# A change to a kernel

A Trainium2 kernel in Tile. Each change is traced through the code before it is run; then its result is given, and at the end why.

## The inputs

From the reference program:

~~~python
D_MODEL = 1024
BATCH = 1
SEQ = 256
DEPTH = 2
BRANCH_WIDTH = 512
N_BRANCHES = 3
SWA_Q_HEADS = 8
SWA_KV_HEADS = 2
SWA_GROUP = SWA_Q_HEADS // SWA_KV_HEADS
SWA_HEAD_DIM = BRANCH_WIDTH // SWA_Q_HEADS
WINDOW = 128
N_BUCKETS = 32
MAX_DISTANCE = 128
CONV_CHANNELS = BRANCH_WIDTH
CONV_WIDTH = 31
MLA_HEADS = 8
MLA_Q_RANK = 256
MLA_KV_RANK = 128
MLA_NOPE_DIM = 64
MLA_ROPE_DIM = 32
MLA_V_DIM = BRANCH_WIDTH // MLA_HEADS
ROPE_THETA = 10000.0
Q_BLOCK = 128
D_FF = 4 * D_MODEL
EPS = 1e-6
NEG_INF = -1e30
IN_SPLIT_SIZES = (
    SWA_Q_HEADS * SWA_HEAD_DIM,
    SWA_KV_HEADS * SWA_HEAD_DIM,
    SWA_KV_HEADS * SWA_HEAD_DIM,
    2 * CONV_CHANNELS,
    MLA_Q_RANK,
    MLA_KV_RANK,
    MLA_ROPE_DIM,
    N_BRANCHES * D_MODEL,
)
IN_COLS = sum(IN_SPLIT_SIZES)
IN_SPLIT_POINTS = tuple(sum(IN_SPLIT_SIZES[: i + 1]) for i in range(len(IN_SPLIT_SIZES) - 1))
GRID_W = 64
CTX_LEN = 256
RET_HEADS = 4
RET_DK = 128
RET_DV = 128
RET_CHUNK = 128
NA_HEADS = 8
def setup_inputs(seed=0):
    out = dict(first_inputs(seed))
    for name, value in second_inputs(seed + 1).items():
        if name != "x":
            out[name + "_2"] = value
    return out
def setup_inputs(seed=0):
    import zlib
    import numpy as np
    out = dict(_drawn_inputs(seed))
    spreads = {}
    factors = {'swa_sinks': 7.705,
     'g_q_norm': 8.0,
     'g_kv_norm': 4.817,
     'b_dw': 2.871,
     'b_conv_ln': 5.753,
     'ctx_2': 3.421,
     'b_mod_2': 5.042,
     'ab_log_decay_2': 28.64,
     'ab_rpb_2': 64.0,
     'pool_scale_2': 5.812,
     'moe_b_r1_2': 40.706,
     'moe_b_r2_2': 46.406}
    for name, (base, spread) in spreads.items():
        noise = np.random.default_rng([zlib.crc32(name.encode()), seed]).standard_normal(out[name].shape)
        drawn = base * np.exp(spread * noise) if base else spread * noise
        out[name] = jnp.asarray(drawn.astype(out[name].dtype))
    for name, factor in factors.items():
        out[name] = (out[name] * factor).astype(out[name].dtype)
    return out
~~~

## The kernel

This version passes the check below. Parts that the changes do not touch are left out, as marked.

~~~python
import math
from contextlib import ExitStack
import numpy as np
import concourse.bass as bass
import concourse.tile as tile
from concourse import mybir
F32 = mybir.dt.float32
F32R = mybir.dt.float32r
BF16 = mybir.dt.bfloat16
U32 = mybir.dt.uint32
I32 = mybir.dt.int32
AF = mybir.ActivationFunctionType
# ... lines 13 to 20 left out
def _rope_cols():
    half = 16
    freqs = np.exp(np.float32(-math.log(10000.0)) * np.arange(half, dtype=np.float32) / np.float32(half))
# ... lines 24 to 52 left out
def pack(items):
    off, parts, o = {}, [], 0
    for n, a in items:
# ... lines 56 to 58 left out
        parts.append(a.astype(np.float32) if a.dtype != np.float32 else a)
# ... lines 60 to 113 left out
def pool_bands():
    s = np.arange(256)[:, None]
    bands = []
    for w in (2, 4, 8, 16):
        lo, hi, r = pool_counts(w)
        m = np.where((s >= lo) & (s < hi), r, 0.0) - (s == np.arange(256))
        bands.append(np.stack([m[:128, :136], m[128:, 120:]]))
# ... lines 121 to 227 left out
class K:
# ... lines 229 to 234 left out
    def pool(self, st, name, bufs=1, **kw):
# ... lines 236 to 254 left out
        nc.tensor.matmul(ps, wh, xh, start=start, stop=False, skip_group_check=True)
        nc.tensor.matmul(ps, wh, xl, start=False, stop=False, skip_group_check=True)
        nc.tensor.matmul(ps, wl, xh, start=False, stop=stop, skip_group_check=True)
    def mmt(self):
        return self.pmm.tile([128, 2, 256], F32, name="mm")
# ... lines 260 to 323 left out
    def s256(self, name, bufs=1):
# ... lines 325 to 352 left out
    def a4(self, name, tag, bufs, shape=(128, 4, 256), dt=F32):
# ... lines 354 to 385 left out
    def t5_bias(self):
# ... lines 387 to 415 left out
        for i in range(3):
# ... lines 417 to 423 left out
            parts.append(bd.rearrange("p g h -> p (g h)"))
# ... lines 425 to 460 left out
        ps = self.smt()
# ... lines 462 to 496 left out
        ps = self.smt()
# ... lines 498 to 509 left out
        ps = self.proj([t["wcq"][l]], xg, blocks=2, width=256, kh=8)[0]
# ... lines 511 to 513 left out
        for b, ps in enumerate(banks):
# ... lines 515 to 575 left out
        live = set(range(len(gens)))
# ... lines 577 to 584 left out
    def attend(self, qk, nkeys, scale, bias, sink, pv):
# ... lines 586 to 589 left out
        for g in range(2):
# ... lines 591 to 615 left out
            for kt in range(nkeys // 128):
# ... lines 617 to 621 left out
                sbs.append(sb)
# ... lines 623 to 625 left out
    def swa(self, l, qT, kT, vr):
        nc, P = self.nc, self.P
        yh, yl = self.ytile("yah"), self.ytile("yal")
        sink = P("sink")[:, l * 8:l * 8 + 8]
        for blk in range(2):
# ... lines 631 to 643 left out
            self.split_to(yps.rearrange("p (a b) -> p a b", a=4), hi=yh[:, :, sl], lo=yl[:, :, sl])
            yield
        return yh, yl
# ... lines 647 to 655 left out
        ps = self.smt()
# ... lines 657 to 693 left out
    def mla(self, l):
        nc, C = self.nc, self.C
        qf, kf, vr = self.qf, self.kf, self.vr
        yh, yl = self.ytile("ych"), self.ytile("ycl")
        for blk in range(2):
# ... lines 699 to 711 left out
            self.split_to(yps, hi=yh[:, :, sl], lo=yl[:, :, sl])
            yield
        return yh, yl
# ... lines 715 to 729 left out
    def conv_tail(self, l, acc):
        nc, P = self.nc, self.P
        ps = self.smt()
# ... lines 733 to 739 left out
        ps = self.smt()
# ... lines 741 to 752 left out
        yh, yl = self.ytile("ybh"), self.ytile("ybl")
        self.split_to(acc, 0.5, hi=yh, lo=yl)
        return yh, yl
    def mlp(self, l):
# ... lines 757 to 770 left out
        def down(g, h):
            for half in range(2):
                src = t["wdn"][l, g * 512:(g + 1) * 512, :].rearrange("(p j) c -> p j c", j=4)[:, 2 * half:2 * half + 2, :]
                wh, wl = self.load_w(src.rearrange("p j c -> p (j c)"))
                for jj in range(2):
                    j = half * 2 + jj
# ... lines 777 to 781 left out
        ps = self.mmt()
# ... lines 783 to 902 left out
        for b, ps in enumerate(self.rows_proj(src(0), x)):
            nc.vector.tensor_copy(kc[:, b, :], ps)
        for b, ps in enumerate(self.rows_proj(src(1), x)):
# ... lines 906 to 925 left out
        for b, ps in enumerate(self.proj(src(2), x)):
            nc.vector.tensor_copy(self.nkc[:, 2 * b:2 * b + 2, :], ps)
        self.nvc = self.pbn.tile([128, 2, 512], F32, name="nvc")
        for b, ps in enumerate(self.rows_proj(src(3), x)):
# ... lines 930 to 933 left out
        for b, ps in enumerate(banks):
# ... lines 935 to 950 left out
        for b, ps in enumerate(self.proj(src(6), x)):
            nc.vector.tensor_copy(nqT[:, 2 * b:2 * b + 2, :], ps)
        nkT = self.n4("nkT")
        for b, ps in enumerate(self.proj(src(2), x)):
            nc.vector.tensor_copy(nkT[:, 2 * b:2 * b + 2, :], ps)
        nv = self.n4("nv", (128, 2, 512))
        for b, ps in enumerate(self.rows_proj(src(3), x)):
# ... lines 958 to 1010 left out
        ps = self.smt()
# ... lines 1012 to 1016 left out
        ps = self.smt()
# ... lines 1018 to 1020 left out
        ps = self.smt()
# ... lines 1022 to 1056 left out
    def state(self, i, j, mu, r, ps, order=(0, 1, 2, 3)):
# ... lines 1058 to 1076 left out
    def na(self, nqT, nkT, nv):
        nc = self.nc
        yt = lambda n: self.pby.tile([128, 4, 256], F32R, name=n, tag="nay")
        yh, yl = yt("nah"), yt("nal")
# ... lines 1081 to 1100 left out
        def back(u):
# ... lines 1102 to 1105 left out
            P = Ps.pop(u)
# ... lines 1107 to 1115 left out
            if h == 7:
                sl = slice(blk * 128, (blk + 1) * 128)
                self.split_to(yps[blk], hi=yh[:, :, sl], lo=yl[:, :, sl])
# ... lines 1119 to 1125 left out
        return yh, yl
    def retention(self, rq, rk, rv, rg):
# ... lines 1128 to 1142 left out
        def back(h):
            att, qd = parts.pop(h)
# ... lines 1145 to 1173 left out
        yh, yl = (self.pby.tile([128, 4, 256], F32R, name=n, tag="rty") for n in ("rth", "rtl"))
        for b in range(2):
# ... lines 1176 to 1179 left out
            self.split_to(ps, hi=yh[:, :, sl], lo=yl[:, :, sl])
        return yh, yl
# ... lines 1182 to 1194 left out
    def pool_mixer(self):
# ... lines 1196 to 1205 left out
        def window(g):
# ... lines 1207 to 1212 left out
            zs[g] = self.hdp.tile([128, 2, 256], F32, name="plz", tag="hT" if g % 2 else "hd")
# ... lines 1214 to 1232 left out
    def moe(self, l, halves=(0, 1)):
# ... lines 1234 to 1248 left out
        psl = self.smt()
        for b in range(2):
            nc.tensor.transpose(psl[:, b * 40:b * 40 + 40], lT[:, b * 128:(b + 1) * 128], self.ident[0:40, 0:40])
        rc, lgt, nr = self.rc[l], sm("lgt", 40), sm("nr", 40)
        for b in range(2):
            V.tensor_scalar(nr[:, b], rc[:, 0], nm[:, b:b + 1], None, op0=ALU.mult)
            V.tensor_add(nr[:, b], nr[:, b], rc[:, 1])
        for b in range(2):
            V.scalar_tensor_tensor(lgt[:, b], psl[:, b * 40:b * 40 + 40], r[:, b:b + 1], nr[:, b], op0=ALU.mult, op1=ALU.add)
        tr = self.trp.tile([128, 2, 1024], F32, name="tr")
        for c in halves:
            for b in range(2):
                nc.scalar.activation(tr[:, b].rearrange("p (k a) -> p k a", k=8)[:, :, c * 64:(c + 1) * 64],
                                     banks[b][c].rearrange("p (a k) -> p k a", k=8), AF.Identity, bias=nm[:, b:b + 1],
                                     scale=r[:, b:b + 1])
        def top(x, n, name):
            m8, i8, ix = sm(name + "m", 8), sm(name + "i", 8, U32), sm(name + "x", n)
            for b in range(2):
                V.max(m8[:, b], x[:, b])
                V.max_index(i8[:, b], m8[:, b], x[:, b])
            V.tensor_copy(ix, i8[:, :, 0:n])
            return m8, ix
        gm, gi = top(lgt[:, :, 0:8], 1, "g")
        off, le = sm("off", 4), sm("le", 32)
        for b in range(2):
            V.tensor_scalar(off[:, b], iota[:, 0:4], gi[:, b], -1.0e38, op0=ALU.not_equal, op1=ALU.mult)
        for b in range(2):
            V.tensor_tensor(le[:, b].rearrange("p (g e) -> p g e", g=4), lgt[:, b, 8:40].rearrange("p (g e) -> p g e", g=4),
                            off[:, b, :, None].to_broadcast([128, 4, 8]), op=ALU.add)
        em, ei = top(le, 2, "e")
        A, o2 = sm("selA", 32, BF16), sm("o2", 32)
        for b in range(2):
            V.tensor_scalar(o2[:, b], iota[:, 0:32], ei[:, b, 1:2], None, op0=ALU.is_equal)
        for b in range(2):
            V.scalar_tensor_tensor(A[:, b], iota[:, 0:32], ei[:, b, 0:1], o2[:, b], op0=ALU.is_equal, op1=ALU.add)
        ps = self.smt()
        nc.tensor.matmul(ps[:, 0:64], self.trib, A.rearrange("p b e -> p (b e)"), start=True, stop=False, skip_group_check=True)
        nc.tensor.matmul(ps[:, 32:64], self.oneb, A[:, 0], start=False, stop=True, skip_group_check=True)
        pos = sm("pos", 32)
        V.tensor_scalar(pos, A, -1.0, 1000.0, op0=ALU.add, op1=ALU.mult)
        V.tensor_add(pos, pos, ps[:, 0:64].rearrange("p (b e) -> p b e", b=2))
        dms = [None] * 16
        def dispatch(p):
            d = self.dmp.tile([128, 2, 2, 64], F32, name="Dm")
            V.tensor_tensor(d, CC("iota")[:, None, None, 0:64].to_broadcast([128, 2, 2, 64]),
                            pos[:, :, 2 * p:2 * p + 2, None].to_broadcast([128, 2, 2, 64]), op=ALU.is_equal)
            dms[p] = d.rearrange("p b e s -> p b (e s)")
        xsel, sct, wsl = [None] * 16, [None] * 16, [None] * 16
        def gather(p):
            dispatch(p)
            xsel[p] = self.xsp.tile([128, 8, 128], F32, name="xs")
        def gather_half(p, h):
            ps = self.pmod.tile([128, 4, 128], F32, name="mod") if h else self.mmt().rearrange("p a b -> p (a b)").rearrange(
                "p (k s) -> p k s", k=4)
            for k in range(4):
                kk = h * 4 + k
                for b in range(2):
                    nc.tensor.matmul(ps[:, k, :], tr[:, b, kk * 128:(kk + 1) * 128], dms[p][:, b], start=(b == 0),
                                     stop=(b == 1))
            ab = self.mod2[l]
            for k in range(4):
                kk = h * 4 + k
                if k % 2:
                    nc.scalar.activation(xsel[p][:, kk, :], ps[:, k, :], AF.Identity, bias=ab[:, 1, kk:kk + 1],
                                         scale=ab[:, 0, kk:kk + 1])
                else:
                    V.tensor_scalar(xsel[p][:, kk, :], ps[:, k, :], ab[:, 0, kk:kk + 1], ab[:, 1, kk:kk + 1], op0=ALU.mult,
                                    op1=ALU.add)
        def scatter(p):
            d = dms[p]
            ps = self.pmod.tile([128, 2, 256], F32, name="mod")
            for b in range(2):
                nc.tensor.transpose(ps[:, 0, b * 128:(b + 1) * 128], d[:, b], self.ident)
            for b in range(2):
                nc.tensor.matmul(ps[:, 1, 0:2], d[:, b], comb[:, b, 2 * p:2 * p + 2], start=(b == 0), stop=(b == 1),
                                 skip_group_check=True)
            s = self.scp.tile([128, 256], F32R, name="sct")
            w = self.scp.tile([128, 1], F32, name="wsl")
            V.tensor_copy(s, ps[:, 0, :])
            V.tensor_copy(w[0:64], ps[0:64, 1, 0:1])
# ... lines 1329 to 1334 stand in the diff
            for j in range(2):
                ps = flat(self.mmt())
                for k in range(8):
                    for e in range(2):
                        mm = nc.tensor.matmul(ps[e * 64:(e + 1) * 64, :], x[:, k, e * 64:(e + 1) * 64],
                                         wts[l, p][j][e][k // 4][:, (k % 4) * 512:(k % 4 + 1) * 512], start=(k == 0),
# ... lines 1341 to 1346 stand in the diff
            hd = self.hdp.tile([128, 512], F32, name="hd")
            nc.scalar.activation(th, g, AF.Tanh, scale=0.5)
            V.scalar_tensor_tensor(th, th, 1.0, g, op0=ALU.add, op1=ALU.mult)
            V.scalar_tensor_tensor(hd.rearrange("p (k a) -> p a k", k=4), th.rearrange("p (a k) -> p a k", k=4), 0.5,
                                   u.rearrange("p (a k) -> p a k", k=4), op0=ALU.mult, op1=ALU.mult)
            return hd
        gather(0)
        gather_half(0, 0)
        gather_half(0, 1)
        hd = gateup(0)
        ge, gs, w1, w2 = sm("ge", 4), sm("gs", 1), sm("w1", 1), sm("w2", 1)
        V.tensor_sub(ge, lgt[:, :, 0:4], bc(gm[:, :, 0:1], 4))
        nc.scalar.activation(ge, ge, AF.Exp)
        V.tensor_reduce(gs, ge, axis=AX.X, op=ALU.add)
        V.reciprocal(gs, gs)
        V.tensor_sub(w2, em[:, :, 1:2], em[:, :, 0:1])
        nc.scalar.activation(w2, w2, AF.Exp)
        V.tensor_scalar(w1, w2, 1.0, None, op0=ALU.add)
        V.reciprocal(w1, w1)
        V.tensor_mul(w1, w1, gs)
        V.tensor_mul(w2, w2, w1)
        comb = sm("comb", 32)
        for b in range(2):
            V.tensor_scalar(comb[:, b], iota[:, 0:32], ei[:, b, 0:1], w1[:, b], op0=ALU.is_equal, op1=ALU.mult)
        V.tensor_mul(o2, o2, bc(w2, 32))
        V.tensor_add(comb, comb, o2)
        scatter(0)
        self.state(l, 0, mu, r, self.pmod.tile([128, 2, 256], F32, name="mod"))
        ps = self.smt()
        nc.tensor.matmul(ps[:, 0:32], self.oneb, A[:, 0], start=True, stop=False)
        nc.tensor.matmul(ps[:, 0:32], self.oneb, A[:, 1], start=False, stop=True)
        ov = sm("ov", 32)
        V.scalar_tensor_tensor(ov, pos, 63.5, comb, op0=ALU.is_ge, op1=ALU.mult)
        cnt = self.sp.tile([128, 1], F32, name="cnt")
        V.tensor_reduce(cnt, ps[:, 0:32], axis=AX.X, op=ALU.max)
        cnti = self.sp.tile([128, 1], I32, name="cnti")
        V.tensor_copy(cnti, cnt)
        cnts = self.cnts = self.sp.tile([128, 32], I32, name="cnts")
        V.tensor_copy(cnts, ps[:, 0:32])
        acc = [self.smt() for _ in range(3)] + [self.pmd.tile([128, 512], F32, name="md")]
        acc = [a.rearrange("p (a b) -> p a b", a=2) for a in acc]
        def down(p, hd):
            ps = flat(self.mmt())
            for k in range(4):
                mm = nc.tensor.transpose(ps[:, k * 128:(k + 1) * 128], hd[:, k * 128:(k + 1) * 128], self.ident)
            hT = self.hdp.tile([128, 4, 128], F32, name="hT")
            nc.scalar.copy(hT.rearrange("p a b -> p (a b)"), ps)
            if p < 15:
                with tc.issue_after(mm.ins):
                    gather_half(p + 1, 1)
            for half in range(2):
                ps = flat(self.mmt())
                for k in range(4):
# ... lines 1400 to 1410 stand in the diff
                    o = acc[dd // 2][:, dd % 2, :]
                    nc.tensor.matmul(o, yh[:, cs], sct[p], start=(p == 0 and dd % 2 == 0), stop=False, skip_group_check=True)
                    nc.tensor.matmul(o, yl[:, cs], sct[p], start=False, stop=(p == 15), skip_group_check=True)
        for p in range(16):
            if p:
                hd = gateup(p)
            with tc.issue_after(self.after):
                if p:
                    scatter(p)
                if p < 15:
                    gather(p + 1)
                    gather_half(p + 1, 0)
            down(p, hd)
            if p != 5:
                self.load()
            if p == 2 and l == 0:
                self.pool_prep()
            if p == 5:
                rv = nc.values_load(cnti[0:1, 0:1], min_val=0, max_val=256)
                with tc.If(rv > 64):
                    self.overflow(l, ov, cnts, tr)
                self.load()
            if p == 14 and l == 1:
                self.gb = self.trp.tile([128, 2, 1024], F32, name="gb", tag="tr")
                nc.scalar.dma_start(self.gb, t["lnout"][None].broadcast_to([128, 2, 1024]))
        for k in range(8):
            V.scalar_tensor_tensor(self.xT[:, k, :], acc[k // 2][:, k % 2, :], m[:, 40 + k:41 + k], self.xT[:, k, :],
                                   op0=ALU.mult, op1=ALU.add)
    def load(self, n=1):
        t, nc = self.t, self.nc
        for _ in range(n):
            g = self.nload
            if g == 96:
                return
            self.nload += 1
            l, p, j = g // 48, g // 3 % 16, g % 3
            name, k = (("wg", 8), ("wu", 8), ("wdn2", 4))[j]
            if p > 1 and j == 0:
                self.rv = [nc.values_load(self.cnts[0:1, 2 * p + e:2 * p + e + 1], engines=[mybir.EngineType.SP], min_val=0,
                                          max_val=256) for e in range(2)]
            w = [[None, None], [None, None]]
            cols = j == 2 and p == 15
            for i, (e, h) in enumerate(((0, 0), (1, 0), (0, 1), (1, 1)) if cols else ((0, 0), (0, 1), (1, 0), (1, 1))):
                i += g % 4 * 4
                v = t[name][l, 2 * p + e].rearrange("(p k) c -> p k c", k=k)
                if len(self.mws) == i:
                    self.mws.append((self.mwp if i < 12 else self.mwq).tile([128, 2048], F32, name="mw", tag=f"mw{i}"))
                wt = w[e][h] = self.mws[i]
                v = v[:, :, h * 512:(h + 1) * 512] if cols else v[:, h * k // 2:(h + 1) * k // 2, :]
                nc.sync.dma_start(wt.rearrange("p (k c) -> p k c", k=4 if cols else k // 2), v,
                                  **(dict(cond=self.rv[e] > 0) if COND and p > 1 else {}))
            self.wts.setdefault((l, p), []).append(w)
    def open_mw(self):
        st = self.smw = ExitStack()
        self.mwp = self.pool(st, "mwp", 1, side="right")
        self.wts, self.mws, self.nload = {}, [], 0
    def open_c(self):
        st = self.sc = ExitStack()
        pc = self.pc = self.pool(st, "pc")
        self.CC = self.const(pc, consts_c(), "cc", "cC", self.nc.gpsimd)
        self.trib, self.oneb = (pc.tile([128, 128], BF16, name=n) for n in ("trib", "oneb"))
        self.nc.vector.tensor_copy(self.trib, self.CC("tri"))
        self.nc.vector.tensor_copy(self.oneb, self.ones)
        self.xsp = self.pool(st, "xsp", 2)
        self.trp = self.pool(st, "trp", 1)
        self.dmp = self.pool(st, "dmp", 3)
        self.scp = self.pool(st, "scp", 3)
        self.hdp = self.pool(st, "hdp", 1)
        self.yp = self.pool(st, "yp", 2)
        self.sp = self.pool(st, "sp3", 1)
        if NMW > 12:
            self.mwq = self.pool(self.smw, "mwq", 1, side="right")
            self.load()
    def overflow(self, l, ov, cnts, tr):
        nc, t, tc = self.nc, self.t, self.tc
        V = nc.vector
        m = self.mc[l]
        flat = lambda ps: ps.rearrange("p a b -> p (a b)")
        ps = flat(self.mmt())
        for b in range(2):
            nc.tensor.transpose(ps[0:32, b * 128:(b + 1) * 128], ov[:, b, :], self.ident)
        ovT = self.yp.tile([32, 256], F32, name="ovT", tag="yh")
# ... lines 1493 to 1502 left out
        with tc.For_i(0, 32, 1) as i:
            c = self.yp.tile([1, 1], I32, name="ovc", tag="yh")
            nc.sync.dma_start(c, t["scr_cnt"][:, bass.ds(i, 1)])
            rv = nc.values_load(c, min_val=0, max_val=256)
            with tc.If(rv > 64):
                row = self.yp.tile([128, 256], F32, name="ovr", tag="yh")
                nc.sync.dma_start(row, t["scr_ov"][bass.ds(i, 1), :].broadcast_to([128, 256]))
                hid = [self.yp.tile([128, 2, 256], F32, name="ohd", tag="yl") for _ in range(2)]
                for c in range(4):
                    pg = self.mmt()
                    for j, src in enumerate((t["wg"], t["wu"])):
                        v = src[l, bass.ds(i, 1), :, c * 128:(c + 1) * 128].rearrange("o (p k) c -> p (o k) c", k=8)
                        for kh in range(2):
                            w = self.hdp.tile([128, 4, 128], F32, name="ow", tag="hT")
# ... lines 1517 to 1526 left out
                for d in range(4):
                    ps = self.mmt()
                    for c in range(4):
                        wd = self.hdp.tile([128, 256], F32, name="owd", tag="hT")
# ... lines 1531 to 1603 left out
~~~

## The check

Each version is built for the chip and then run in the instruction-level simulator with its race detector on. The run must end, and the outputs must be finite and agree with the reference within bounds. A version can fail by a data race, a semaphore race, a deadlock, NaN or inf, wrong values, a read of memory that it has not written, or a refusal by the build. The simulator fills memory that was never written with NaN and refuses most reads of bytes that still belong to an earlier tile. Tile gives a tile its slot at its first write; tiles of one tag take their slots in the order in which the code first writes them, while other ready work may be reordered; a deadlock over slots is found when the kernel is built.

## Change 1, to the kernel above

~~~diff
--- before.py
+++ after.py
@@ -1329,6 +1329,7 @@
             V.tensor_copy(w[64:128], ps[64:128, 1, 1:2])
             sct[p], wsl[p] = s, w
         wts = self.wts
+        late = []
         def gateup(p):
             x = xsel[p]
             outs = []
@@ -1341,6 +1342,9 @@
                                          stop=(k == 7), skip_group_check=True)
                 outs.append(ps)
                 self.load()
+                if late:
+                    self.after = mm.ins
+                    combine()
             self.after = mm.ins
             g, u = outs
             th = self.hdp.tile([128, 512], F32, name="th")
@@ -1400,11 +1404,19 @@
                     for e in range(2):
                         o = k * 512 if p == 15 else (k % 2) * 1024 + half * 512
                         w = wts[l, p][2][e][half if p == 15 else k // 2]
-                        nc.tensor.matmul(ps[e * 64:(e + 1) * 64, :], hT[:, k, e * 64:(e + 1) * 64], w[:, o:o + 512],
+                        mm = nc.tensor.matmul(ps[e * 64:(e + 1) * 64, :], hT[:, k, e * 64:(e + 1) * 64], w[:, o:o + 512],
                                          start=(k == 0), stop=(k == 3), skip_group_check=True)
                 yh = self.yp.tile([128, 512], F32R, name="yh")
                 yl = self.yp.tile([128, 512], F32R, name="yl")
                 self.split_to(ps, wsl[p], hi=yh, lo=yl)
+                late.append((p, half, yh, yl))
+            self.after = mm.ins
+            combine()
+            if p == 15:
+                combine()
+        def combine():
+            p, half, yh, yl = late.pop(0)
+            with tc.issue_after(self.after):
                 for d in range(4):
                     dd = half * 4 + d
                     cs = slice(d * 128, (d + 1) * 128)
~~~

### Trace

1. Hunks in order.
 - 1329: adds `late = []`, a Python list local to one `moe` call. No memory is touched.
 - 1341: in `gateup`, after the matmuls of each `j`, a non-empty `late` sets `self.after = mm.ins` and calls `combine()`.
 - 1400: the down matmul is kept as `mm`. Each half appends `(p, half, yh, yl)`. After both halves `self.after = mm.ins` and one `combine()` runs (two when `p == 15`). The old scatter-back matmuls into `acc` move into `combine`, under `tc.issue_after(self.after)`. Touched: `yp` tags `yh` and `yl` (bufs 2), `scp` tag `sct` (bufs 3), and the four `acc` PSUM tiles.

2. Names. `combine` is defined after `gateup`, and `hd = gateup(0)` runs before that definition. Is it an unbound closure call? `late` is empty at that time, so `if late:` skips it. `combine` reads `acc`, `sct`, `yh`, `yl`: `acc` is bound before `def down`, and `sct[p]` is bound by `scatter(p)`, which precedes `down(p, hd)`. In `down`, `mm` is first the transpose handle, used in `issue_after(mm.ins)`, then rebound by the down matmuls, so `self.after` gets the last matmul of half 1. Names hold.

3. Queue by hand.
 - p=0: `gateup(0)` pops nothing. `down(0)` appends (0,0) and (0,1) and pops (0,0). Left: (0,1).
 - p=1: `gateup(1)`, j=0 pops (0,1); j=1 finds it empty. `down(1)` appends two and pops (1,0).
 - p=5: `gateup(5)` pops (4,1), `down(5)` pops (5,0). Left: (5,1).
 - p=15: `gateup(15)` pops (14,1), `down(15)` pops (15,0) and (15,1). Left: nothing.
 Every half is combined once, before `acc` is read into `self.xT`.

4. Accumulation flags. `start=(p == 0 and dd % 2 == 0)`: dd 0 and 2 open `acc[0]` and `acc[1]` in (0,0); dd 4 and 6 open `acc[2]` and `acc[3]` in (0,1). Each start is the first matmul in its own bank; the odd dd then finds clear bits in its own columns and overwrites, as the Trainium skill's PSUM page describes for two groups sharing a bank with one first_mm. The p order is unchanged, 0 to 15 for every bank, so sums are unchanged. The bank is not reopened by a later start.

5. Order edges. Can `issue_after` make a cycle? In `gateup` the anchor is the last matmul of the `j` just traced, and the combine matmuls are traced later on the same engine, so the edges point forward. After j=1 `self.after` is set again, so `scatter` and `gather` keep their earlier anchor. No cycle from these edges alone.

6. Slots of `sct`. `sct[p]` now lives until `gateup(p+1)`, j=0. `scatter(p+1)` is traced after that, so two at most are live by need, against three slots. Closed by `self.scp = self.pool(st, "scp", 3)`.

7. Slots of `yh` and `yl` in the steady loop. Before `down(6)` the previous half 1 has been popped in `gateup(6)`, so half 0 and half 1 of p=6 fill the two slots; half 1 of p stays held across the loop body's end. The steady sequence writes at most two while holding two, with `yp` at bufs 2. No stall there. But the held slot across the end of the body raises a question: does anything between `down(p, hd)` and `gateup(p+1)` need `yp`?

8. Between the two stand `self.load()`, `pool_prep` at p=2 (its body is left out), the `gb` tile of `trp` at p=14 for l=1, and at p=5:
 `with tc.If(rv > 64):` / `self.overflow(l, ov, cnts, tr)`.
 At that point (5,1) is in `late`. Its `yh` and `yl` were written by `split_to`, but their readers, the combine matmuls, are not traced until `gateup(6)`, after the If. A release depends on all accessors, so one `yh` slot and one `yl` slot stay taken until then.

9. What `overflow` asks of `yp`. Under tag `yh`: `ovT`, then `ovc` and `ovr` in the loop. Printed code suggests these may pass through a single slot one after another: `ovc` is consumed by `values_load` before `ovr` is written. The reader of `ovT` lies in left-out lines.
 Under tag `yl`: `hid = [self.yp.tile([128, 2, 256], F32, name="ohd", tag="yl") for _ in range(2)]`. Two tiles of 2 × 256 columns hold the four 256-wide hidden chunks of `for c in range(4)`, and the second phase, `for d in range(4)` with inner `for c in range(4)`, needs every chunk for each `d`. So both are live together: two `yl` slots are wanted, and only one is free. The lines that index `hid` are left out, but the shape, the count and the two loop nests show this need.

10. Can the held slot be released first? The second `ohd` cannot be written until (5,1)'s `yl` is released, which needs combine (5,1). That combine is traced after the If, and carries an edge to the last j=0 matmul of `gateup(6)`, also after the If. An If block is scheduled as a discrete unit whose instructions do not interleave with outside ones, so the combine cannot be slipped between the first and the second `ohd`. Could it be hoisted wholly before the If? It would have to pass, along with `gateup(6)`'s matmuls, a control-flow block traced earlier; nothing printed allows that. The wait is therefore circular: the If waits on a slot, and the slot's release waits behind the If.

11. Does the runtime value matter? No: `tc.If` is traced whatever `rv` turns out to be, so the slots are allotted while building, for l=0 already. Before the change both halves' combine matmuls were traced inside `down(5)`, so both `yl` slots could be free when the If began; that explains why bufs 2 sufficed.

12. Remaining places. Space: no tile or pool is added. Operands: the combine matmuls are the old ones, with SBUF operands and PSUM output. Races: dependencies of `yh`, `yl`, `sct` and `acc` are tracked by tile access, unaffected by the move. The weight tiles in `self.mws` keep their load order, since each `self.load()` stays in place.

13. Weighing. Values, flags and ordering hold in the plain loop. The one fault is the `yl` slot carried across the p=5 If, while `overflow` needs both slots of that tag. It does not depend on data and would be met when the schedule is built. The forecast is a slot deadlock found at build; the remaining doubt is the unseen lines that use `hid`.

Verdict before the run: it deadlocks (chance of passing: 6 in 100).

### Result

The version deadlocked.

~~~text
DeadlockException: Deadlock detected!
Tile Dm_13130 (needed by I-13131, InstTensorTensor from kernel.py::1293) is waiting for a slot of tag 'Dm' (without tag= or offset=, a tile's tag is its name) of pool 'dmp' (bufs=3); all of that tag's slots are held by Dm_12369, Dm_12812, Dm_12971.
Tile ovT_12457 (needed by I-12453, BassTileConditionalBlock from kernel.py::1442) is waiting for a slot of tag 'yh' of pool 'yp' (bufs=2); only 1 of that tag's slots is held (by yh_12427), but this control-flow block can't start until as many are free as its body uses.
If the tiles on a line above must be live at the same time, raise bufs= for their tag or give some of them another tag.
  line 1612, in kernel: with tile.TileContext(nc) as tc:
~~~

## Trying a fix

Steps 8 and 10 found it: half (5,1) waits in `late` across the If. The message names tag `yh`, not step 9's `yl`: `yh_12427` holds one of 2 slots; `ovT_12457`'s block needs more. `Dm_13130` likely queues behind. Repair: empty `late` before that If; other iterations stay deferred.

~~~diff
--- before.py
+++ after.py
@@ -1413,5 +1413,5 @@
             self.after = mm.ins
             combine()
-            if p == 15:
+            if p in (5, 15):
                 combine()
         def combine():
~~~

With `down(5)` calling `combine()` twice, (5,0) and (5,1) are both read before the If is traced, so both slots of `yh` and `yl` can come free for it. `gateup(6)` then finds `late` empty, and `down(6)` pops (6,0) as usual; the order per bank of `acc` is unchanged. No tile is added. The doubt left is a second deadlock over `Dm`, or left-out `pool_prep` needing `yp` at p=2. Chance of passing: 88 in 100.

The patched version passed the check.

The run confirms that popping (5,1) inside `down(5)` removes the slot deadlock; the patched version was not run on a chip. It cures the fault and gives up one deferral in each `moe` call: (5,1) no longer waits for `gateup(6)`. "other iterations stay deferred" is too wide: p=15 already combined both halves in `down`. The link from `Dm` and the need of `pool_prep` were guesses at left-out lines or unseen order; the check passed with both unchanged.

## Why change 1 failed

The message gives what blocks here: this control-flow block can't start until as many slots of tag `yh` are free as its body uses.

The late combine cannot go first. Its `issue_after` anchor in `gateup(6)` writes a tile of tag "mm", which `overflow` takes earlier in the code, and tiles of one tag are first written in code order.

Before the change each half was combined inside `down`, ahead of the If.

On a chip. The build stops while the instructions are being ordered, so no program exists and nothing reaches a chip.

The trace in hindsight. The forecast was right. Steps 8 and 10 decided it: a held slot across the p=5 If, and a circular wait.

Step 9's "may pass through a single slot one after another" does not let the block start: with one of the two `yh` slots held, the message still refuses it. The trace blamed `yl` instead, which the message does not name; that step rested on left-out lines that index `hid`.

Step 10 is false in "nothing printed allows that": `Dm_12812` and `Dm_12971`, likely from gathers traced after the If, hold slots, so later work did pass it.

Step 13 is false in "The one fault is the `yl` slot": the slot that the message names is of tag `yh`. Whether `yl` alone would have blocked stays open, since the patched version frees both tags before the If.

To carry over. When a change defers the last reader of a pooled tile past a control-flow block, check that the tag's slots not held at the block's start are as many as the block's body uses beyond any that its own tiles already hold, as `tr` does here. If they are not, check whether the deferred reader depends on anything that cannot go before the block, such as a tile whose tag the block uses earlier in the code.
